# A change to a kernel

A Trainium2 kernel in raw Bass. Each change is traced through the code before it is run; then its result is given, and at the end why.

## The inputs

From the reference program:

~~~python
D_MODEL = 1024
BATCH = 1
SEQ = 256
DEPTH = 1
N_MEM = 256
EPS = 1e-6
S5_WIDTH = D_MODEL // 2
S5_GROUP = 16
S5_GROUPS = S5_WIDTH // S5_GROUP
S5_STATE = 64
DT_MIN = 1e-3
DT_MAX = 1e-1
M_WIDTH = D_MODEL // 2
M_HEADS = 4
M_HEAD_DIM = M_WIDTH // M_HEADS
M_CONV = 4
M_CHUNK = 128
X_HEADS = 4
X_HEAD_DIM = D_MODEL // X_HEADS
D_FF = ((8 * D_MODEL // 3 + 255) // 256) * 256
FFN_CONV = 3
IN_WIDTHS = (S5_WIDTH, M_WIDTH, M_WIDTH, M_WIDTH, M_WIDTH, M_HEADS, M_HEADS, 2 * D_MODEL)
IN_WIDTH = sum(IN_WIDTHS)
DEPTH_2 = 2
Q_BLOCK = 128
LN_EPS = 1e-5
RMS_EPS = 1e-5
N_BUCKETS = 32
MAX_DISTANCE = 2048
N_BIAS_COLS = 16
A_HEADS = 4
A_QK = 64
A_V = 128
B_PAIRS = ((128, 1), (512, 4), (2048, 16))
B_HEADS = 4
B_DIM = 64
C_HEADS = 8
C_KV_GROUPS = 2
C_DIM = 64
CMP_LEN = 32
CMP_STRIDE = 16
CMP_HIDDEN = 256
SLC_BLOCK = 64
SLC_TOP_N = 16
SLC_Q_CHUNK = 32
WIN_SIZE = 512
D_HEADS = 8
D_Q_LORA = 384
D_KV_LORA = 256
D_NOPE = 64
D_ROPE = 32
D_V = 64
ROPE_THETA = 10000.0
CONV_W = 3
def setup_inputs(seed=0):
    out = dict(first_inputs(seed))
    for name, value in second_inputs(seed + 1).items():
        if name != "x":
            out[name + "_2"] = value
    return out
def setup_inputs(seed=0):
    import zlib
    import numpy as np
    out = dict(_drawn_inputs(seed))
    spreads = {}
    factors = {'s5_lam_re': 64.0,
     's5_lam_im': 41.72,
     's5_b_re': 60.504,
     's5_b_im': 59.528,
     's5_c_re': 58.384,
     's5_c_im': 59.496,
     's5_log_dt': 43.184,
     's5_b_glu': 8.0,
     'm_conv_b': 8.0,
     'm_b_i': 8.0,
     'm_norm_g': 4.997,
     'b_gate': 8.0,
     'x_norm_g': 8.0,
     'mem_norm_g': 8.0,
     'f_norm_g': 3.629,
     'f_conv_b': 7.372,
     'ev_lambda_2': 3.395,
     'ev_subln_2': 8.0,
     'od_cmp_pe_2': 8.0,
     'od_q_norm_2': 8.0,
     'od_kv_norm_2': 8.0,
     'ffn_conv_b_2': 8.0}
    for name, (base, spread) in spreads.items():
        noise = np.random.default_rng([zlib.crc32(name.encode()), seed]).standard_normal(out[name].shape)
        drawn = base * np.exp(spread * noise) if base else spread * noise
        out[name] = jnp.asarray(drawn.astype(out[name].dtype))
    for name, factor in factors.items():
        out[name] = (out[name] * factor).astype(out[name].dtype)
    return out
~~~

## The kernel

This version passes the check below. Parts that the changes do not touch are left out, as marked.

~~~python
import math
from contextlib import ExitStack
import concourse.bass as bass
from concourse import mybir
F32 = mybir.dt.float32
F32R = mybir.dt.float32r
BF16 = mybir.dt.bfloat16
I32 = mybir.dt.int32
ACT = mybir.ActivationFunctionType
ALU = mybir.AluOpType
AX = mybir.AxisListType
P = 128
# ... lines 13 to 16 left out
FT = FF // P
FI = FT // 2
# ... lines 19 to 28 left out
WAY_OUT = (0, 1, 3, 2)
# ... lines 30 to 44 left out
class Sem:
# ... lines 46 to 50 left out
    def last(self):
# ... lines 52 to 64 left out
class Kernel:
    def __init__(self, nc, ins, out):
        self.nc, self.I, self.out = nc, ins, out
        self.T, self.A, self.V, self.G, self.S = nc.tensor, nc.scalar, nc.vector, nc.gpsimd, nc.sync
# ... lines 69 to 84 left out
        self.s_hi, self.s_lo, self.s_unit = sem("s_w_high"), sem("s_w_low"), sem("s_unit_done")
# ... lines 86 to 99 left out
    def setup_memory(self):
# ... lines 101 to 114 left out
        self.early = ExitStack()
        self.ring = self.early.enter_context(nc.sbuf_tensor("ring", [P, RING, SLOT], F32))
        self.memT = self.early.enter_context(nc.sbuf_tensor("memT", [P, KD, SEQ], F32))[:, :, :]
        self.ar = self.early.enter_context(nc.sbuf_tensor("arena", [P, 32 * 1024], F32))
# ... lines 119 to 142 left out
    def a1(self, ins):
        ins.then_inc(*self.s_act.inc())
        self.A.wait_ge(*self.s_act.last())
    def v1(self, ins):
        ins.then_inc(*self.s_dve.inc())
        self.V.wait_ge(*self.s_dve.last())
    def g1(self, ins):
        ins.then_inc(*self.s_pool.inc())
        self.G.wait_ge(*self.s_pool.last())
    def done(self, eng, ins, s):
        ins.then_inc(*s.inc())
        eng.wait_ge(*s.last())
# ... lines 155 to 159 left out
    def filled(self, mm, b, also=(), by=None):
        by = by or self.s_filled[b]
        mm.then_inc(*by.inc())
        return self.fill(b, by, also)
    def fill(self, b, by, also=()):
        self.fills[b] += 1
        f = (b, self.fills[b], by.last())
        for a in (b, *also):
# ... lines 168 to 286 left out
        I = self.I
# ... lines 288 to 309 left out
    def sync_loads(self):
        S, I = self.S, self.I
# ... lines 312 to 340 left out
        S.wait_ge(*self.s_vec.last())
    def sync_block1(self):
        S, I = self.S, self.I
# ... lines 344 to 360 left out
    def pe_unit(self, u, ready=None):
# ... lines 362 to 372 left out
        for hh in range(halves):
            b = self.next_bank()
            self.take(b)
            for j in range(2):
                o = self.ps[:, b, j * n:(j + 1) * n]
                for kk in range(k):
                    if ready is not None and j == 0 and kk % 2 == 0:
                        T.wait_ge(*ready[kk // 2])
                    for q, (w, x) in enumerate(pairs):
                        first, last = kk == 0 and q == 0, kk == k - 1 and q == len(pairs) - 1
                        if kind == "F":
                            mm = T.matmul(o, w[:, kk, hh * 256 + j * P:hh * 256 + (j + 1) * P], x[:, kk, :], start=first, stop=last)
                        else:
                            mm = T.matmul(o, x[:, kk, j * P:(j + 1) * P], w[:, kk, hh * 256:hh * 256 + n], start=first, stop=last)
# ... lines 387 to 415 left out
    def pe_block1(self):
# ... lines 417 to 420 left out
        T.wait_ge(*self.s_vec.last())
# ... lines 422 to 517 left out
    def pe_s5_c(self):
# ... lines 519 to 524 left out
        self.cn_fill = self.filled(mm, 3, also=(2,))
    def pe_s5_in(self, c4):
# ... lines 527 to 531 left out
        self.bu_fills.append(self.filled(mm, 3, also=(0, 1, 2)))
# ... lines 533 to 550 left out
    def pe_mlstm_rows(self):
# ... lines 552 to 556 left out
        self.ar_fill = self.filled(mm, 1, also=(0,))
    def pe_mlstm_scores(self):
# ... lines 559 to 572 left out
        self.qk_fill = self.filled(mm, 1, also=(0,))
    def pe_mlstm_turn(self):
# ... lines 575 to 580 left out
        self.c_fill = self.filled(mm, 3, also=(2,))
# ... lines 582 to 586 left out
        self.st_fill = self.filled(mm, 1, also=(0,))
# ... lines 588 to 736 left out
    def dve_block1(self):
# ... lines 738 to 748 left out
        V.wait_ge(*self.s_vec.last())
# ... lines 750 to 1020 left out
        G, I = self.G, self.I
# ... lines 1022 to 1084 left out
    def late_memory(self):
        self.early.close()
# ... lines 1087 to 1101 left out
        self.ar = self.sb("arena_late", [P, self.arena_cols])
        self.hparts = (self.hTr[:, 0], self.hTr[:, 1])
        self.att_at, self.bt_at = 0, self.arena_cols - NCLS * 256
    def late_units(self):
        I = self.I
# ... lines 1107 to 1110 left out
        def ffn(w_up, w_down, first, then=()):
            up, down = w_up.rearrange("(k p) n -> p k n", p=P), w_down.rearrange("(k p) n -> p k n", p=P)
            at, then = {}, list(then)
            def add(n, i):
                if n == "d":
                    lu.append(((2, D), lambda v: [(v, down[:, 2 * i:2 * i + 2, :])], 1, True))
                else:
                    c0 = 256 * (i + FI * (first if n == "a" else 1 - first))
# ... lines 1119 to 1121 left out
                add("a", i)
                add("b", i)
            for i in range(2, FI - 1):
                add("d", i - 2)
                add("a", i)
                if i in (4, 6, 8) and then:
                    then.pop(0)()
                add("b", i)
            for n, i in (("a", FI - 1), ("d", FI - 1), ("b", FI - 1), ("d", FI - 3), ("d", FI - 2)):
                add(n, i)
            return at
        def way_out(w, k=KD):
            at = {c: unit(w, c * 256, k) for c in WAY_OUT}
            return [at[c] for c in range(4)]
        wk = I["od_w_in_2"][0].rearrange("(k p) n -> p k n", p=P)
        self.u_wq = [unit(I["x_wq"][0], c * 256) for c in range(4)]
        self.u_wo = way_out(I["x_wo"][0])
        self.ev_order = [4, 5, 8, 0, 1, 2, 3, 6, 7, *range(9, 15)]
        at = {}
        def ev(c):
            at[c] = unit(I["ev_w_in_2"][0], c * 256)
        self.u_ffn = [ffn(I["f_w_up"][0], I["f_w_down"][0], 0, [lambda c=c: ev(c) for c in self.ev_order[0:3]])]
        for c in self.ev_order[3:]:
            ev(c)
        self.u_ev = [at[c] for c in range(15)]
        self.u_evo = way_out(I["ev_w_out_2"][0], 6)
        self.u_od = []
        def od(c, n):
            self.u_od.append(unit(I["od_w_in_2"][0], 1280 + c, per=n))
        self.u_ffn.append(ffn(I["ffn_w_up_2"][0], I["ffn_w_down_2"][0], 1,
                              [lambda c=c, n=n: od(c, n) for c, n in ((0, 256), (256, 256), (512, 184))]))
        self.u_kv = []
        for kv in range(2):
            lu.append(((KD, 256), lambda v, kv=kv: [
                (v[:, :, 64 * j:64 * j + 64], wk[:, :, 512 + 128 * kv + 64 * (j // 2):576 + 128 * kv + 64 * (j // 2)])
                for j in range(4)], 4, True))
            self.u_kv.append(len(lu) - 1)
        self.u_q, self.u_k, self.u_uq, self.u_cmp = [], [], [], []
        def queries(i):
            lu.append(((KD, 2, 2, 64), lambda v: [
                (v[:, :, m, g, :], wk[:, :, g * 256 + (2 * i + m) * 64:g * 256 + (2 * i + m) * 64 + 64])
                for m in range(2) for g in range(2)], 4, True))
            self.u_q.append(len(lu) - 1)
        def keys(i):
            lu.append(((KD, 256), lambda v, c0=768 + 128 * i: [
                (v[:, :, 128 * b:128 * b + 128], wk[:, :, c0 + 256 * b:c0 + 128 + 256 * b]) for b in range(2)], 2, True))
            self.u_k.append(len(lu) - 1)
        def compress(i):
            kv, half = divmod(i, 2)
            w1 = I["od_cmp_w1_2"][0, kv].rearrange("(j p) n -> p j n", p=P)
            lu.append(((8, 256), lambda v: [(v, w1[:, 8 * half:8 * half + 8, :])], 1, False))
            self.u_cmp.append(len(lu) - 1)
        queries(0)
        self.u_uq.append(unit(I["od_w_uq_2"][0], 0, 3, 512, False))
        queries(1)
        compress(0)
        keys(0)
        self.u_uq.append(unit(I["od_w_uq_2"][0], 512, 3, 256, False))
        keys(1)
        compress(1)
        self.u_uk = unit(I["od_w_uk_2"][0], 0, 2, 512, False)
        self.u_odo = [unit(I["od_w_out_2"][0], 0)]
        self.u_uv = unit(I["od_w_uv_2"][0], 0, 2, 512, False)
        compress(2)
        compress(3)
        at = {c: unit(I["od_w_out_2"][0], c * 256) for c in WAY_OUT[1:]}
        self.u_odo += [at[c] for c in range(1, 4)]
        self.u_ffn.append(ffn(I["ffn_w_up_2"][1], I["ffn_w_down_2"][1], 1))
        turns = [*self.u_wq]
        inner = [self.u_kv[0], self.u_kv[1], self.u_q[0], self.u_uq[0], self.u_q[1], self.u_cmp[0], self.u_uq[1], self.u_k[0],
                 self.u_cmp[1], self.u_k[1], self.u_uk, self.u_uv, self.u_cmp[2], self.u_cmp[3]]
        for out, ff, then in ((self.u_wo, self.u_ffn[0], [self.u_ev[c] for c in self.ev_order]),
                              (self.u_evo, self.u_ffn[1], self.u_od + inner), (self.u_odo, self.u_ffn[2], [])):
            turns += [out[c] for c in WAY_OUT]
            turns += [ff["a", 0], ff["b", 0], ff["a", 1], ff["b", 1]]
            for i in range(2, FI - 1):
                turns += [ff["d", i - 2], ff["a", i], ff["b", i]]
            turns += [ff["a", FI - 1], ff["b", FI - 1], ff["d", FI - 3], ff["d", FI - 2], ff["d", FI - 1]]
# ... lines 1200 to 1206 stand in the diff
            self.before[ff["d", FI - 1]] = out[WAY_OUT[2]]
            for u, place, last in zip(then, (8192, 12288, 16384), (ff["a", 0], ff["b", 0], None)):
                self.aside[u], self.before[u] = place, last
        self.split_no, self.slot, self.raw_count, self.frees = [], {}, [], {}
        sums, n_split, kept = [0] * RAW, 0, []
        for u, (_, _, n, split) in enumerate(lu):
            sums[u % RAW] += 16 * n
            self.raw_count.append(sums[u % RAW])
            self.split_no.append(n_split)
            if split:
                n_split += 1
                if u not in self.aside:
# ... lines 1219 to 1225 stand in the diff
            a = self.over[self.aside[u]]
            return a[:, 0, 0:n], a[:, 1, 0:n]
        s = self.slot[u]
        return self.w2p[:, s, 0, 0:n], self.w2p[:, s, 1, 0:n]
    def raw_view(self, u):
        dims = self.lu[u][0]
        return shaped(self.raw[:, u % RAW, 0:math.prod(dims)], dims)
    def raw_in(self, u):
        return self.s_raw[u % RAW].at(self.raw_count[u])
    def unit_done(self, u):
        return self.s_unit.at(self.turn[u] + 1)
    def sync_unit(self, u):
        S = self.S
        if u >= RAW:
            if self.lu[u - RAW][3]:
                S.wait_ge(*self.s_lo.at(2 * self.split_no[u - RAW] + 2))
            else:
                S.wait_ge(*self.unit_done(u - RAW))
        for dst, src in self.lu[u][1](self.raw_view(u)):
            S.dma_start(dst, src).then_inc(*self.s_raw[u % RAW].inc(16))
    def act_split(self, u):
        if u >= len(self.lu) or not self.lu[u][3]:
            return
        A, (high, _) = self.A, self.parts_of(u)
        h = math.prod(self.lu[u][0]) // 2
        A.wait_ge(*self.raw_in(u))
        if self.before.get(u) is not None:
            A.wait_ge(*self.unit_done(self.before[u]))
        for i in range(2):
            c = slice(i * h, (i + 1) * h)
            self.done(A, A.copy(high[:, c], self.raw[:, u % RAW, c]), self.s_hi)
    def dve_split(self, u):
        if u >= len(self.lu) or not self.lu[u][3]:
            return
        V, s, (high, low) = self.V, self.split_no[u], self.parts_of(u)
        h = math.prod(self.lu[u][0]) // 2
        for i in range(2):
            c = slice(i * h, (i + 1) * h)
            V.wait_ge(*self.s_hi.at(2 * s + i + 1))
            self.done(V, V.tensor_tensor(low[:, c], self.raw[:, u % RAW, c], high[:, c].bitcast(F32), ALU.subtract), self.s_lo)
    def act_freed(self, u):
        for v in self.frees[u]:
            self.act_split(v)
    def dve_freed(self, u):
        for v in self.frees[u]:
            self.dve_split(v)
    def pe_parts(self, u):
        s, dims = self.split_no[u], self.lu[u][0]
        self.T.wait_ge(*self.s_lo.at(2 * s + 2))
        return tuple(shaped(a, dims) for a in self.parts_of(u))
    def pe_ready(self, ready, tiles, kk):
        for t in tiles:
            i = 2 * t + kk // 4
            if ready[i] is not None:
                self.T.wait_ge(*ready[i])
                ready[i] = None
    def pe_late(self, u, kind, xT, ready=None, between=None, bank=None):
        T = self.T
        dims, _, _, split = self.lu[u]
        if split:
            wh, wl = self.pe_parts(u)
            if len(dims) == 4:
                wh, wl = (a.rearrange("p k m g c -> p k (m g c)") for a in (wh, wl))
            xh, xl = xT
            pairs = ((wh, xh), (wh, xl), (wl, xh)) if kind == "F" else ((wh, xh), (wl, xh), (wh, xl))
        else:
            T.wait_ge(*self.raw_in(u))
            pairs = ((self.raw_view(u), xT),)
        k = dims[0]
        halves, fills = max(1, math.prod(dims[1:]) // 256), []
        for hh in range(halves):
            b = self.next_bank() if bank is None else bank
            self.take(b)
            for j in range(2):
                o = self.ps[:, b, j * 256:(j + 1) * 256]
                if j and between is not None:
                    between()
                for kk in range(k):
                    if ready is not None:
                        self.pe_ready(ready, range(NT) if kind == "F" else (j,), kk)
                    for q, (w, x) in enumerate(pairs):
                        first, last = kk == 0 and q == 0, kk == k - 1 and q == len(pairs) - 1
                        if kind == "F":
                            mm = T.matmul(o, w[:, kk, hh * 256 + j * P:hh * 256 + (j + 1) * P], x[:, kk, :], start=first, stop=last)
                        else:
                            mm = T.matmul(o, x[:, kk, j * P:(j + 1) * P], w[:, kk, hh * 256:hh * 256 + 256], start=first, stop=last)
# ... lines 1312 to 1398 left out
    def dve_ln_tile(self, t):
# ... lines 1400 to 1402 left out
        if t == 0:
            for r in range(2):
                V.wait_ge(*self.s_rows[r].last())
# ... lines 1406 to 1415 left out
    def new_ffn(self, l, at):
        self.ff, self.ff_kind, self.ff_base = self.u_ffn[l], 1 if l == 0 else 2, FI * l
# ... lines 1418 to 1423 left out
    def pe_ffn(self, then=None):
        T = self.T
        self.up_fills = self.pe_first([self.ff["a", 0], self.ff["b", 0]], (256, 256))
# ... lines 1427 to 1434 left out
        for i in range(2, FI - 1):
# ... lines 1436 to 1438 left out
        self.pe_up("a", FI - 1)
        self.pe_up("b", FI - 1)
        self.pe_down(FI - 3)
# ... lines 1442 to 1452 left out
                    self.take(b)
                for kk in range(KD):
                    if t == 0 and j == len(units) - 1 and kk == turn_at:
                        self.pe_turned(2)
                    self.pe_ready(self.ready, (t,), kk)
                    for q, (w, x) in enumerate(((wh, xh), (wl, xh), (wh, xl))):
                        mm = T.matmul(self.ps[:, b, t * n[j]:(t + 1) * n[j]], x[:, kk, t * P:(t + 1) * P], w[:, kk, :],
                                      start=kk == 0 and q == 0, stop=kk == KD - 1 and q == 2)
                if t:
                    fills.append(self.filled(mm, b, by=self.s_unit))
            if t == 0:
                self.pe_turned(3)
        self.rot = 1
        return fills
    def up_bank(self, n, i):
        return 4 + 2 * (i % 2) + (n == "b")
    def pe_turn_unit(self, j, b):
        T = self.T
        self.take(b)
        for m in range(2):
            for t in range(NT):
                mm = T.transpose(self.ps[:, b, m * 256 + t * P:m * 256 + (t + 1) * P], self.upT[j][:, t, m * P:(m + 1) * P], self.ident)
        return self.filled(mm, b)
    def act_up_turn(self, f, j):
        self.A.wait_ge(*self.full(f))
        self.drain(self.A, self.A.copy(self.upT[j], self.bank2(f)), f)
    def pe_up(self, n, i, half=None):
        T, u = self.T, self.ff[n, i]
        b = self.up_bank(n, i)
        wh, wl = self.pe_parts(u)
        self.take(b)
        xh, xl = self.hparts
        for m in range(2) if half is None else (half,):
            for kk in range(KD):
                for q, (w, x) in enumerate(((wh, xh), (wh, xl), (wl, xh))):
                    mm = T.matmul(self.ps[:, b, m * 256:m * 256 + 256], w[:, kk, m * P:(m + 1) * P], x[:, kk, :],
                                  start=kk == 0 and q == 0, stop=kk == KD - 1 and q == 2)
        if half != 0:
            self.ff_fills[n, i] = self.filled(mm, b, by=self.s_unit)
    def pe_down(self, i):
        T = self.T
        self.pe_parts(self.ff["d", i])
        T.wait_ge(*self.gated(i))
        for tt in range(NT):
            for hf in range(2):
                mm = self.pe_down_bank(i, tt, hf)
        mm.then_inc(*self.s_unit.inc())
    def pe_down_bank(self, i, tt, hf, stop=False):
        wh, wl = (shaped(a, (2, D)) for a in self.parts_of(self.ff["d", i]))
        gh, gl = self.gTr[i % 2][:, 0], self.gTr[i % 2][:, 1]
        for m in range(2):
            for q, (g, w) in enumerate(((gh, wh), (gh, wl), (gl, wh))):
                mm = self.T.matmul(self.ps[:, 2 * tt + hf, :], g[:, m, tt * P:(tt + 1) * P], w[:, m, hf * 512:(hf + 1) * 512],
                                   start=False, stop=stop and m == 1 and q == 2, skip_group_check=True)
        return mm
    def pe_down_last(self, last):
        T, i = self.T, FI - 1
        self.y_fills = []
        for tt in range(NT):
            for d in (i - 1, i):
                if tt == 0:
                    self.pe_parts(self.ff["d", d])
                    T.wait_ge(*self.gated(d))
                for hf in range(2):
                    if tt == hf == 1 and d == i and not last:
                        self.pe_turned(0)
                    mm = self.pe_down_bank(d, tt, hf, stop=d == i)
                    if d == i:
                        self.y_fills.append(self.filled(mm, 2 * tt + hf, by=self.s_unit if tt == hf == 1 else None))
                    elif tt == hf == 1:
                        mm.then_inc(*self.s_unit.inc())
        if not last:
            self.pe_turned(1)
    def act_ffn(self, cols, out):
        self.act_freed(out[WAY_OUT[1]])
        self.act_freed(out[WAY_OUT[3]])
        for j, f in enumerate(self.up_fills):
            self.act_up_turn(f, j)
# ... lines 1531 to 1542 stand in the diff
                self.A.wait_ge(*self.unit_done(self.ff["d", i - 2]))
            self.act_high(i)
        self.act_ask(ACT.Sqrt)
    def act_conv(self, n, i, cols):
        A, f, y = self.A, self.ff_fills[n, i], self.y[i % 2][n == "b"]
        A.wait_ge(*self.full(f))
        if i >= 2:
            A.wait_ge(*self.gated(i - 2))
        bank = self.bank2(f)
        for m in range(2):
            ins = A.activation(y[:, m, :], bank[:, m, :], ACT.Identity, bias=cols("b", n, 2 * i + m), scale=cols(2, n, 2 * i + m))
            if m:
                self.done(A, ins, self.s_tap)
            else:
                self.a1(ins)
    def act_conv_b(self, i, cols):
        if self.ff_kind == 1:
            self.act_conv("b", i, cols)
    def act_gate(self, i):
        self.act_gelu(i)
        self.act_high(i)
    def act_gelu(self, i):
        y = self.y[i % 2][0]
        self.A.wait_ge(*self.drained(self.ff_fills["a", i]))
        self.done(self.A, self.A.activation(y, y, ACT.Gelu_apprx_tanh), self.s_gelu)
    def act_high(self, i):
        if self.ff_kind == 1:
            self.A.wait_ge(*self.s_prod.next("A"))
        else:
            self.A.wait_ge(*self.drained(self.ff_fills["b", i]))
        self.done(self.A, self.A.copy(self.gTr[i % 2][:, 0], self.g32[i % 2]), self.s_ghi)
    def dve_ffn(self, cols, out):
        self.dve_freed(out[WAY_OUT[1]])
        self.dve_freed(out[WAY_OUT[3]])
# ... lines 1577 to 1587 stand in the diff
    def dve_conv(self, n, i, cols):
        V, f, y = self.V, self.ff_fills[n, i], self.y[i % 2][n == "b"]
        bank = self.bank2(f)
        V.wait_ge(*self.s_tap.next("V"))
        for m in range(2):
            for d, tap in ((1, 1), (2, 0)):
                ins = V.scalar_tensor_tensor(y[:, m, d:SEQ], bank[:, m, 0:SEQ - d], cols(tap, n, 2 * i + m), y[:, m, d:SEQ],
                                             ALU.mult, ALU.add)
                if m == 1 and d == 2:
                    self.drain(V, ins, f)
                else:
                    self.v1(ins)
    def dve_conv_b(self, i, cols):
        if self.ff_kind == 1:
            self.dve_conv("b", i, cols)
    def dve_gate(self, i):
        V, p = self.V, i % 2
        y, g, fb = self.y[p], self.g32[p], self.ff_fills["b", i]
        V.wait_ge(*self.s_gelu.next("V"))
        if self.ff_kind == 1:
            self.done(V, V.tensor_tensor(g, y[0], y[1], ALU.mult), self.s_prod)
        else:
            V.wait_ge(*self.full(fb))
            ins = V.tensor_tensor(g, y[0], self.bank2(fb), ALU.mult)
            self.drain(V, ins, fb)
        V.wait_ge(*self.s_ghi.next("V"))
        self.done(V, V.tensor_tensor(self.gTr[p][:, 1], g, self.gTr[p][:, 0].bitcast(F32), ALU.subtract), self.s_g)
    def new_attention(self, groups):
        self.att = groups
        self.sc = [self.place(self.att_at + i * 1024, 1024) for i in range(2)]
        self.pt = [self.place(self.att_at + 2048 + i * 1024, 1024) for i in range(2)]
        self.nm, self.dn = ([self.sm(8) for _ in range(4)] for _ in range(2))
    def scores(self, i):
        return self.ps[:, 2 * (i % 2):2 * (i % 2) + 2, :].rearrange("p a n -> p (a n)")
    def pe_attention(self, quarters, start=0):
        n = len(self.att)
        for i in range(start, n + 1):
            if i < n:
                self.pe_turn(i)
            if i + 2 < n:
                self.pe_scores(i + 2)
            if i > start:
                self.pe_values(i - 1)
            for q, b in quarters.get(i, ()):
                self.pe_y(q, b)
    def pe_scores(self, i):
        g, p = self.att[i], i % 2
        self.take(2 * p, 2 * p + 1)
        S = self.scores(i)
        for c0, w, lhsTs, rhss in g["qk"]:
            for kk, (l, r) in enumerate(zip(lhsTs, rhss)):
                mm = self.T.matmul(S[:, c0:c0 + w], l, r, start=kk == 0, stop=kk == len(lhsTs) - 1)
        g["s"] = self.filled(mm, 2 * p + 1, also=(2 * p,))
    def pe_turn(self, i):
        g, bl = self.att[i], self.att[i]["blocks"]
        self.T.wait_ge(*self.drained(g["s"]))
        g["t"] = []
        for b0 in range(0, len(bl), 4):
            bank = 4 + b0 // 4
            self.take(bank)
            for j, (c0, w) in enumerate(bl[b0:b0 + 4]):
                mm = self.T.transpose(self.ps[0:w, bank, j * P:(j + 1) * P], self.sc[i % 2][:, c0:c0 + w], self.ident)
            g["t"].append(self.filled(mm, bank))
    def pe_values(self, i):
        g, p = self.att[i], i % 2
        kw = g["blocks"][0][1]
        self.take(6 + p)
        self.pe_wait_drained(g["t"])
        for c0, n, terms in g["pv"]:
            for kk, (b, r) in enumerate(terms):
                mm = self.T.matmul(self.ps[:, 6 + p, c0:c0 + n], self.pt[p][0:kw, b * P:(b + 1) * P], r,
                                   start=kk == 0, stop=kk == len(terms) - 1)
        g["o"] = self.filled(mm, 6 + p)
    def act_attention(self, quarters, start=0, also={}, made=1):
        n = len(self.att)
        for i in range(start, n + 1):
            if i < n:
                self.act_turned(i)
            if start + made <= i + 1 < n:
                self.act_exp(i + 1)
            if i in also:
                also[i]()
            for q in quarters.get(i, ()):
                self.act_y(q)
# ... lines 1672 to 1702 left out
    def dve_attention(self, quarters, start=0, also={}):
        n = len(self.att)
        for i in range(start, n + 1):
            if i < n:
                self.dve_turned(i)
            if i < n and self.att[i]["whole"]:
                self.dve_sum(i)
            if i + 2 < n:
                self.dve_max(i + 2)
            if i > start:
                self.dve_out(i - 1)
            if i in also:
                also[i]()
            for q in quarters.get(i, ()):
                self.dve_y(q)
# ... lines 1718 to 1782 left out
        S, rb = self.S, self.I["rel_bias_2"]
# ... lines 1784 to 1811 left out
    def pe_way_out(self, units, last):
        T, order = self.T, [units[c] for c in WAY_OUT]
        xh, xl = self.hparts
        self.out_fills = {}
        for t, j in ((None, 0), *((t, j) for t in range(NT) for j in (1, 2, 3))):
# ... lines 1817 to 1821 left out
            for tt in range(NT) if t is None else (t,):
                o = self.ps[:, b, 256 * tt:256 * tt + 256] if t is None else self.ps[:, b, 0:256]
                for kk in range(k):
                    if t is None and tt == 0 and kk == 4:
                        self.pe_y(*last)
# ... lines 1827 to 1859 left out
        c, f = columns[-1]
        self.done(self.A, self.act_square(t, c, w, f, scr, parts), self.s_ss)
        self.act_root(ss[:, t:t + 1])
    def dve_sumsq(self, t, parts, ss, eps):
        V = self.V
        V.wait_ge(*self.s_ss.next("V"))
        self.v1(V.tensor_reduce(ss[:, t:t + 1], parts[:, t, :], AX.X, ALU.add))
        self.dve_var(ss[:, t:t + 1], D, eps)
    def dve_rms_quarters(self, t, parts, ss, dst, row, s):
        V = self.V
        self.dve_sumsq(t, parts, ss, RMS_EPS_1)
        V.wait_ge(*self.s_std.next("V"))
        self.v1(V.reciprocal(ss[:, t:t + 1], ss[:, t:t + 1]))
        for h in range(2):
            c = slice(512 * h, 512 * h + 512)
            self.done(V, V.scalar_tensor_tensor(dst[:, t, c], self.X[:, t, c], ss[:, t:t + 1], row[:, c], ALU.mult, ALU.mult), s)
    def dve_add_chunk(self, c, f, alpha=None):
        V, xs = self.V, self.X[:, :, c * 256:(c + 1) * 256]
        V.wait_ge(*self.full(f))
        if alpha is None:
            self.drain(V, V.tensor_tensor(xs, xs, self.bank2(f), ALU.add), f)
        else:
            self.drain(V, V.scalar_tensor_tensor(xs, xs, alpha, self.bank2(f), ALU.mult, ALU.add), f)
            self.dve_stats(c, xs)
    def cross_attention(self):
        W, scr = self.place(6144, NT, D), self.place(18432, D)
        qT, y = self.place(4096, 8, SEQ), self.place(6144, NT, D)
        ss1, ss2, ss_f = self.sm(NT), self.sm(NT), self.sm(NT)
        sq = self.sm(NT * 4).rearrange("p (t c) -> p t c", t=NT)
        xrow = self.place(17408, D)
        W2, scr2 = self.place(0, NT, D), self.place(3072, D)
        qf = [None] * 4
        self.upT = [self.place(3072 + 512 * j, NT, 256) for j in range(2)]
        self.new_attention([self.cross_group(t, hp, qT, y) for hp in range(2) for t in range(NT)])
        self.new_y(y, [lambda g=g: self.drained(self.att[g]["o"]) for g in (0, 2, 1, 3)])
        self.bias_memory()
        T = self.T
        hf = self.next_norm(W, self.s_xn, 0)
        self.pe_out1()
        out1 = self.out_fills
        self.pe_bias_rows()
        q_fills = self.pe_first(self.u_wq[0:2], (256, 256))
        qf[0] = self.pe_turn_unit(0, 4)
        def second():
            qf[1] = self.pe_turn_unit(1, 5)
        qf[2] = self.pe_late(self.u_wq[2], "F", self.hparts, between=second)[0]
        self.pe_wait_drained(qf[0:2])
        self.pe_scores(0)
        qf[3] = self.pe_late(self.u_wq[3], "F", self.hparts)[0]
        self.pe_scores(1)
        self.pe_wait_drained(qf[2:4])
        self.pe_attention({2: [(0, 0)], 3: [(2, 1)], 4: [(1, 2)]})
        wf = self.next_norm(W2, self.s_xn, 4)
        self.pe_way_out(self.u_wo, (3, 3))
        self.new_ffn(0, 0)
        self.ev_hf = self.pe_ffn((self.X, self.s_final, 0))
        self.ev_fills = self.pe_first([self.u_ev[c] for c in self.ev_order[0:3]], (256, 256, 256), 0)
        S = self.S
        S.wait_ge(*self.split1_done(32))
        self.sync_unit(0)
        S.wait_ge(*self.full(self.eu_fills[31][-1]))
        for u in range(1, RAW):
            self.sync_unit(u)
        self.sync_bias_table()
        self.sync_bias_rows()
        for u in range(RAW, len(self.lu)):
            self.sync_unit(u)
        A = self.A
        self.act_ask(ACT.Sqrt)
        for u, last in zip(self.u_wq, (34, 35)):
            A.wait_ge(*self.split1_done(last))
            self.act_split(u)
        for t in range(NT):
            self.a1(self.act_square(t, 0, 256, self.eu_fills[32][0], scr, sq))
        self.act_rms_tile(0, 256, [(j, out1[0, j]) for j in (1, 2, 3)], scr, sq, ss1)
        for j in (1, 2):
            self.a1(self.act_square(1, j, 256, out1[1, j], scr, sq))
            self.act_quarter(hf, j - 1)
# ... lines 1938 to 1951 stand in the diff
        out = self.out_fills
        for t in range(NT):
            self.a1(self.act_square(t, WAY_OUT[0], 256, out[None, 0], scr2, sq))
        self.act_rms_tile(0, 256, [(WAY_OUT[j], out[0, j]) for j in (1, 2, 3)], scr2, sq, ss2)
        for j in (1, 2, 3):
            if j < 3:
                self.a1(self.act_square(1, WAY_OUT[j], 256, out[1, j], scr2, sq))
                self.act_quarter(wf, j - 1)
        self.act_rms_tile(1, 256, [(WAY_OUT[3], out[1, 3])], scr2, sq, ss2)
        self.act_quarter(wf, 2)
        self.act_quarter(wf, 3)
        def cols(tap, n, m):
            name, r = {0: ("f_conv_w01", 0), 1: ("f_conv_w01", 44), 2: ("f_conv_w2", 0), "b": ("f_conv_b", 0)}[tap]
            return self.col(name, m + FT * (n == "b") + r)
        self.act_ffn(cols, self.u_wo)
        ef, down = self.ev_hf, self.y_fills
        self.act_rms_tile(0, 512, [(h, down[h]) for h in range(2)], scr2, sq, ss_f)
        self.act_quarter(ef, 0)
        self.a1(self.act_square(1, 0, 512, down[2], scr2, sq))
        self.act_quarter(ef, 1)
        self.act_rms_tile(1, 512, [(1, down[3])], scr2, sq, ss_f)
        self.act_quarter(ef, 2)
        self.act_quarter(ef, 3)
        V = self.V
        self.dve_add_chunk(0, self.eu_fills[32][0])
        self.dve_split1(35)
        self.dve_bias_table()
        for u in self.u_wq[0:2]:
            self.dve_split(u)
        for j in (1, 2, 3):
            self.dve_add_tile(j, out1[0, j], 0)
        V.wait_ge(*self.s_xrow.at(16))
        self.dve_rms_quarters(0, sq, ss1, W, xrow, self.s_xn)
        for j in (1, 2):
            self.dve_add_tile(j, out1[1, j], 1)
            self.dve_quarter(hf, j - 1)
        self.dve_add_tile(3, out1[1, 3], 1)
# ... lines 1989 to 2003 stand in the diff
        for j in (1, 2, 3):
            self.dve_add_tile(WAY_OUT[j], out[0, j], 0)
        V.wait_ge(*self.s_rows[1].at(16))
        self.dve_rms_quarters(0, sq, ss2, W2, self.rowsb[:, 1, :], self.s_xn)
        for j in (1, 2):
            self.dve_add_tile(WAY_OUT[j], out[1, j], 1)
            self.dve_quarter(wf, j - 1)
        self.dve_add_tile(WAY_OUT[3], out[1, 3], 1)
        self.dve_rms_quarters(1, sq, ss2, W2, self.rowsb[:, 1, :], self.s_xn)
        self.dve_quarter(wf, 2)
        self.dve_quarter(wf, 3)
        self.dve_ffn(cols, self.u_wo)
        V.wait_ge(*self.s_rows[0].at(16))
        sq2 = sq[:, :, 0:2]
        self.dve_add_half(0)
        self.dve_add_half(1)
        self.dve_rms_quarters(0, sq2, ss_f, self.X, self.rowsb[:, 0, :], self.s_final)
        self.dve_add_half(2)
        self.dve_quarter(ef, 0)
        self.dve_quarter(ef, 1)
        self.dve_add_half(3)
        self.dve_rms_quarters(1, sq2, ss_f, self.X, self.rowsb[:, 0, :], self.s_final)
        self.dve_quarter(ef, 2)
        self.dve_quarter(ef, 3)
        G = self.G
        G.wait_ge(*self.s5sem["merged"].at(4))
        G.dma_start(xrow, self.I["x_norm_g"][0].partition_broadcast(P)).then_inc(*self.s_xrow.inc(16))
        self.pool_bias_rows()
        G.dma_start(self.place(20480, 4, 64), self.I["ev_lambda_2"][0].partition_broadcast(P)).then_inc(*self.s_lp.inc(16))
        self.G.wait_ge(*self.full(self.att[-1]["s"]))
        self.pool_rows(1, self.I["f_norm_g"][0])
        self.pool_rows(0, self.I["final_norm_g"])
    def cross_group(self, t, hp, qT, y):
        def out(ps, ri, f):
            o = y[:, t, hp * 512:hp * 512 + 512].rearrange("p (h d) -> p h d", h=2)
            self.drain(self.V, self.V.tensor_tensor(o, ps.rearrange("p (h d) -> p h d", h=2), bc(ri, 2, [P, 2, 256]), ALU.mult), f)
        h0 = 2 * hp
        return self.group(
            1 / 16, None,
            [(j * 256, 256, [qT[:, 2 * (h0 + j) + k, t * P:(t + 1) * P] for k in range(2)],
              [self.kX[:, 2 * (h0 + j) + k, :] for k in range(2)]) for j in range(2)],
            [(0, 256), (256, 256)], [(b * P, P) for b in range(4)],
            [(j * 256, 256, [(2 * j + kt, self.vX[:, kt, (h0 + j) * 256:(h0 + j + 1) * 256]) for kt in range(2)]) for j in range(2)], out)
    def even_layer(self):
        p = self.place
        qa, ka, va = p(4096, 8, SEQ), p(6144, 4, SEQ), p(7168, NT, 512)
        B = [[p(8192 + i * 2048, 4, SEQ), p(9216 + i * 2048, 2, SEQ), p(9728 + i * 2048, 2, SEQ)] for i in range(3)]
        y, sq = p(14336, NT, 768), p(17408, P)
        self.ev_tmp, lp = p(18944, 512).rearrange("p (h d) -> p h d", h=4), p(20480, 4, 64)
        self.lam, l2, ss = self.sm(1), self.sm(2), self.sm(8)
        self.lr = [self.sm(4) for _ in range(2)]
        groups = []
        for t in range(NT):
            for mp in range(2):
                groups.append(self.causal(
                    t, [mp * 4 + h for h in range(4)], lambda m: [qa[:, m, :]], lambda m: [ka[:, m // 2, :]],
                    (0, 4, self.BTl[:, 0:4, :]), 0.125, lambda m, kt: va[:, kt, (m % 4) * P:(m % 4 + 1) * P], P,
                    self.diff_out(t, mp, y)))
        for t in range(NT):
            step = 2 if t == 0 else 1
            for h0 in range(0, 4, step):
                groups.append(self.dilated_group(t, list(range(h0, h0 + step)), B, y))
        self.new_attention(groups)
        self.new_stats(4)
        self.new_y(y, [lambda: self.s_subln.at(1), lambda: self.drained(self.att[5]["o"]),
                       lambda: self.s_subln.at(2), lambda: self.drained(self.att[9]["o"])], 6)
        head = lambda tt, h: y[:, tt, h * P:(h + 1) * P]
        apart = lambda a: a.rearrange("p (m g) t -> p g m t", g=2)
        T = self.T
        first = self.ev_order[0:3]
        pf = dict(zip(first, self.ev_fills))
        banks = {6: 6, 7: 7, 9: 5, 10: 5, 11: 7, 12: 6, 13: 4, 14: 6}
        for c in self.ev_order[3:]:
            between = None
            if c == 14:
                def between():
                    self.pe_wait_drained([pf[12], pf[13]])
                    self.pe_scores(4)
# ... lines 2082 to 2103 left out
        self.act_freed(self.u_ffn[0]["d", FI - 3])
        self.act_freed(self.u_ffn[0]["d", FI - 2])
        for c in self.ev_order:
# ... lines 2107 to 2119 left out
            if c not in (*first, 14):
                self.act_freed(self.u_ev[c])
# ... lines 2122 to 2138 left out
        self.act_attention({8: [0], 9: [2, 1]}, 4, {5: lambda: self.act_split(self.u_evo[WAY_OUT[1]])})
        V = self.V
        self.dve_freed(self.u_ffn[0]["d", FI - 3])
        self.dve_freed(self.u_ffn[0]["d", FI - 2])
        for c in self.ev_order:
# ... lines 2144 to 2168 left out
            if c not in (*first, 14):
                self.dve_freed(self.u_ev[c])
# ... lines 2171 to 2192 left out
        self.dve_attention({8: [0], 9: [2, 1]}, 4, {4: lambda: normed(1), 6: lambda: self.dve_split(self.u_evo[WAY_OUT[1]])})
# ... lines 2194 to 2201 left out
        self.layer_tail(0, self.u_evo, [self.u_evo[WAY_OUT[2]]])
# ... lines 2203 to 2228 left out
    def layer_tail(self, l, units, after):
# ... lines 2230 to 2245 left out
        for u in after:
            self.act_split(u)
        self.act_ask(ACT.Sqrt)
        self.act_freed(units[WAY_OUT[0]])
# ... lines 2250 to 2255 left out
        for u in after:
            self.dve_split(u)
        self.dve_add_chunk(WAY_OUT[0], out[None, 0], ALPHA)
        self.dve_freed(units[WAY_OUT[0]])
        for j in (1, 2, 3):
            self.dve_add_tile(WAY_OUT[j], out[0, j], 0, ALPHA)
        self.dve_ln_tile(0)
        for j in (1, 2):
            self.dve_add_tile(WAY_OUT[j], out[1, j], 1, ALPHA)
            self.dve_quarter(hf, j - 1)
        self.dve_add_tile(WAY_OUT[3], out[1, 3], 1, ALPHA)
# ... lines 2267 to 2294 left out
    def odd_layer(self):
# ... lines 2296 to 2368 left out
        self.act_freed(self.u_ffn[1]["d", FI - 3])
        self.act_freed(self.u_ffn[1]["d", FI - 2])
# ... lines 2371 to 2374 left out
        self.act_split(self.u_q[0])
        self.act_drain_gain(cqf, cqT, "od_q_norm_2", kt=3)
        self.act_split(self.u_q[1])
        self.act_split(self.u_k[0])
        self.act_split(self.u_k[1])
# ... lines 2380 to 2383 left out
        self.act_split(self.u_odo[0])
# ... lines 2385 to 2389 left out
        self.act_attention({9: [0], 10: [1, 2]}, made=2)
        V = self.V
        self.dve_freed(self.u_ffn[1]["d", FI - 3])
        self.dve_freed(self.u_ffn[1]["d", FI - 2])
# ... lines 2394 to 2397 left out
        self.dve_split(self.u_q[0])
# ... lines 2399 to 2401 left out
        self.dve_split(self.u_q[1])
# ... lines 2403 to 2405 left out
        self.dve_split(self.u_k[0])
# ... lines 2407 to 2409 left out
        self.dve_split(self.u_k[1])
# ... lines 2411 to 2414 left out
        self.dve_split(self.u_odo[0])
# ... lines 2416 to 2433 left out
        self.dve_attention({9: [0], 10: [1, 2]})
# ... lines 2435 to 2443 left out
        self.layer_tail(1, self.u_odo, [self.u_odo[c] for c in WAY_OUT[1:3]])
# ... lines 2445 to 2567 left out
    def store(self):
        S, X = self.S, self.X
# ... lines 2570 to 2573 left out
        S.wait_ge(*self.s_out.last())
# ... lines 2575 to 2631 left out
~~~

## The check

Each version is built for the chip and then run in the instruction-level simulator with its race detector on. The run must end, and the outputs must be finite and agree with the reference within bounds. A version can fail by a data race, a semaphore race, a deadlock, NaN or inf, wrong values, a read of memory that it has not written, or a refusal by the build. The simulator fills memory that was never written with NaN and refuses most reads of bytes that still belong to an earlier tile.

## Change 1, to the kernel above

~~~diff
--- before.py
+++ after.py
@@ -1200,7 +1200,7 @@
             turns += then
         assert sorted(turns) == list(range(len(lu)))
         self.turn = {u: i for i, u in enumerate(turns)}
-        self.aside, self.before = {}, {}
+        self.aside, self.before = {self.u_wq[2]: 8192}, {self.u_ffn[0]["a", 0]: self.u_wq[2]}
         for out, ff, then in ((self.u_wo, self.u_ffn[0], [self.u_ev[c] for c in self.ev_order[0:3]]),
                               (self.u_evo, self.u_ffn[1], self.u_od), (self.u_odo, self.u_ffn[2], [])):
             self.aside.update({out[WAY_OUT[2]]: 4096, ff["a", 0]: 8192, ff["b", 0]: 12288, ff["d", FI - 1]: 4096})
@@ -1219,7 +1219,8 @@
                     self.slot[u] = len(kept) % 2
                     self.before[u] = last = kept[-2] if len(kept) >= 2 else None
                     kept.append(u)
-                self.frees.setdefault(last, []).append(u)
+                if u != self.u_wq[2]:
+                    self.frees.setdefault(last, []).append(u)
     def parts_of(self, u):
         n = math.prod(self.lu[u][0])
         if u in self.aside:
@@ -1531,12 +1532,16 @@
         self.act_conv("a", 0, cols)
         self.act_conv_b(0, cols)
         self.act_gate(0)
+        early = FI - 2 if self.ff_kind == 1 else None
         for i in range(1, FI):
-            self.act_freed(self.ff["a", i])
+            if i - 1 != early:
+                self.act_freed(self.ff["a", i])
             self.act_conv("a", i, cols)
             self.act_freed(self.ff["b", i])
             self.act_conv_b(i, cols)
             self.act_gelu(i)
+            if i == early:
+                self.act_freed(self.ff["a", i + 1])
             if i <= FI - 3:
                 self.act_freed(self.ff["d", i - 1])
             if i == FI - 1:
@@ -1577,11 +1582,15 @@
         self.dve_conv("a", 0, cols)
         self.dve_conv_b(0, cols)
         self.dve_gate(0)
+        early = FI - 2 if self.ff_kind == 1 else None
         for i in range(1, FI):
-            self.dve_freed(self.ff["a", i])
+            if i - 1 != early:
+                self.dve_freed(self.ff["a", i])
             self.dve_conv("a", i, cols)
             self.dve_freed(self.ff["b", i])
             self.dve_conv_b(i, cols)
+            if i == early:
+                self.dve_freed(self.ff["a", i + 1])
             if i <= FI - 3:
                 self.dve_freed(self.ff["d", i - 1])
             self.dve_gate(i)
@@ -1938,14 +1947,14 @@
         self.act_rms_tile(1, 256, [(3, out1[1, 3])], scr, sq, ss1)
         self.act_quarter(hf, 2)
         self.act_quarter(hf, 3)
+        self.act_split(self.u_wq[2])
         self.act_up_turn(q_fills[0], 0)
         self.act_freed(self.u_wq[0])
         self.act_up_turn(q_fills[1], 1)
-        for u in self.u_wq[1:3]:
-            self.act_freed(u)
+        self.act_freed(self.u_wq[1])
         self.act_exp(0)
         A.wait_ge(*self.unit_done(self.u_wq[3]))
-        self.act_attention({2: [0], 3: [2], 4: [1, 3]}, also={0: lambda: self.act_split(self.u_wo[WAY_OUT[1]])})
+        self.act_attention({2: [0], 3: [2], 4: [1, 3]}, also={0: lambda: self.act_freed(self.u_wq[3])})
         self.act_split(self.u_wo[WAY_OUT[2]])
         self.act_freed(self.u_wo[WAY_OUT[0]])
         self.act_ask(ACT.Sqrt)
@@ -1989,15 +1998,16 @@
         self.dve_rms_quarters(1, sq, ss1, W, xrow, self.s_xn)
         self.dve_quarter(hf, 2)
         self.dve_quarter(hf, 3)
+        self.dve_split(self.u_wq[2])
         self.dve_bias_rows()
         for c in range(4):
             if c == 3:
                 self.dve_max(0)
-            if c != 2:
-                self.dve_freed(self.u_wq[(0, 1, None, 2)[c]])
+            if c < 2:
+                self.dve_freed(self.u_wq[c])
             self.dve_evac(qf[c], qT[:, 2 * c:2 * c + 2, :])
         self.dve_max(1)
-        self.dve_attention({2: [0], 3: [2], 4: [1, 3]}, also={0: lambda: self.dve_split(self.u_wo[WAY_OUT[1]])})
+        self.dve_attention({2: [0], 3: [2], 4: [1, 3]}, also={0: lambda: self.dve_freed(self.u_wq[3])})
         self.dve_split(self.u_wo[WAY_OUT[2]])
         self.dve_add_chunk(WAY_OUT[0], out[None, 0])
         self.dve_freed(self.u_wo[WAY_OUT[0]])
~~~

### Trace

1. The diff, hunk by hunk.
- `aside` starts with `u_wq[2]` at 8192, and `before` makes the first FFN's `a0` follow `u_wq[2]`.
- `u_wq[2]` leaves `frees`. The two `w2p` slots shift by one from `u_wq[3]` on, because `u_wq[2]` is now aside.
- `act_ffn` and `dve_ffn`: for `ff_kind == 1`, `freed(a, FI-1)` moves from i = FI-1 to i = FI-2.
- ACT cross attention: `act_split(u_wq[2])` moves to after the last `act_quarter`. `act_freed(u_wq[2])` goes. `also[0]` becomes `act_freed(u_wq[3])`.
- DVE cross attention: the same, with `dve_split`/`dve_freed`.
- Semaphores touched: `s_hi`, `s_lo`, `s_raw`, `s_unit`.

2. Unit numbers. The units `u_wq` are 0 to 3. `way_out` creates chunks in the order `WAY_OUT = (0, 1, 3, 2)`, so `u_wo[0]`=4, `u_wo[1]`=5, `u_wo[3]`=6, `u_wo[2]`=7. FFN `a0`=8, `b0`=9, `a1`=10, `b1`=11. `out[WAY_OUT[2]]` is `u_wo[3]`, unit 6, aside at 4096. All of units 0 to 11 are taken as split, and the explicit split calls agree with that. `split_no` then equals the unit number here.

3. Slots and frees after the change. `self.before[u] = last = kept[-2] if len(kept) >= 2 else None` runs only for units not aside. The line `self.frees.setdefault(last, []).append(u)` stands outside that inner `if`, so an aside unit goes under the previous kept unit's `last`.
- kept grows 0, 1, 3, 4, 5, 7, 10, 11.
- 3 has last 0, 4 has last 1, and 5 has last 3. Unit 6 is aside, so `last` stays 3.
- 7 has last 4, and 8 and 9 (aside) also go under 4.
- Result: frees[0]=[3], frees[1]=[4], frees[3]=[5, 6], frees[4]=[7, 8, 9], frees[5]=[10], frees[7]=[11].
The inclusion of aside units is intended elsewhere: 8 and 9 have no other printed split call.

4. Does `u_wq[2]` at 8192 collide with `a0`? `act_split(8)` waits `unit_done(2)` through `before[8]`, and the aside branch never overwrites that entry. The DVE's low write waits on that ACT copy through `s_hi`. The attention buffers occupy 0 to 4096, `qT` 4096 to 6144 and `y` 6144 to 8192, so the printed places in this phase leave 8192 to 12288 alone. The mapping `self.over` is left out. On the printed lines this suspicion closes.

5. Is the split order before attention kept? ACT does 0, 1 in its loop, then 2, then frees[0]=3, then frees[1]=4. DVE does 0, 1, 2, 3, 4 in the same order. The counts run `s_hi` 1 to 10 and `s_lo` 1 to 10, matching `2 * s + i + 1`. Unit 4 waits `unit_done(1)`, and PE finishes unit 1 in `pe_first` with no need of unit 4. No cycle appears here.

6. FFN reorder, FI = 11, early = 9 for kind 1. The tail of `lu` is a9, b9, a10, d10 (aside), b10, d8, d9. That gives frees[a9]=[a10, d10], frees[b9]=[b10], frees[a10]=[d8]. At i=9 ACT runs freed(a9), freed(b9), gelu, then freed(a10), so the order is a10, d10, b10, d8, as in `lu`. At i=10 the test `i - 1 != early` skips the second call. The wait for a10's completion needs bank 4, last used by a8, whose conv is past. `pe_up("a", 10)` itself waits only on its weights and that bank. DVE keeps the same unit order. This place split-counts correctly, and each unit appears once.

7. Is every unit split once in cross attention? `also={0: lambda: self.act_freed(self.u_wq[3])}` runs `for v in self.frees[u]: self.act_split(v)` over [5, 6]. The next line after attention, an unchanged one, is `self.act_split(self.u_wo[WAY_OUT[2]])`, which is unit 6 again. DVE does the same: `dve_freed(u_wq[3])` splits 5 and 6, then `dve_split(u_wo[WAY_OUT[2]])` splits 6 again. The old code called `act_split(u_wo[WAY_OUT[1]])`, unit 5 alone, at that point, so unit 6 was split once.

8. Do waits make the second split harmless? Counts:
- The first split of 6 takes `s_hi` to 14 and `s_lo` to 14. The second takes both to 16.
- On the second pass ACT waits `raw_in(6)`, which is already met.
- DVE waits `s_hi.at(13)` and `at(14)`, both met by the first pass. DVE may thus read `high` while ACT's second copy writes it. Nothing printed orders the two, and the engines are independent processors (the Trainium skill, architecture page).
- `sync_unit(6 + RAW)` waits only `s_lo.at(14)`, met by the first pass. Its DMA rewrites `raw[:, 6 % RAW]` while both engines read that slot the second time. No wait ahead of that DMA covers those reads.
- `pe_parts(6)` waits `s_lo.at(14)`, so PE may read unit 6's parts while the second split rewrites them.

9. Does the excess fade? Unit 7 has split_no 7, and DVE waits `s_hi` 15 and 16, which the repeat of 6 supplies. `pe_parts(7)` waits `s_lo` 16, also supplied by the repeat. PE can therefore read slot 1 before unit 7 is written there. Every later unit stays two counts ahead, so reads of weights and reuse of raw slots lose their protection for the rest of the kernel.

10. Placement of the early split. If `over[4096]` lies at arena 4096 to 8192, as its numbers suggest, the first split of 6 at attention step 0 also covers `qT` and `y` while `pe_scores(2)` and `pe_scores(3)` still need `qT`. `over` is left out, so this is secondary; step 8 does not need it.

11. Deadlock: extra increments only loosen `wait_ge`, so none follows. A semaphore race: `s_hi` is incremented by ACT and `s_lo` by DVE, each in queue order, so the counters themselves stay ordered. Wrong or stale weights may follow, but the unordered accesses come first. The FFN hunk and the 8192 hunk hold; the double split of unit 6 is met on every schedule. The forecast is a data race, first on unit 6's high part or its raw slot.

Verdict before the run: it fails with a data race (chance of passing: 4 in 100).

### Result

The version failed with a data race.

~~~text
RaceCondition: Single-core race (core 0)
WRITE(parts4096) without proper synchronization with prior op READ(arena_late) which is PE instruction #1291, but this WRITE is only synchronized with PE instructions through #1290.
Prior Instruction I-2822 :  PE Matmult wait:S[s_drained1]>=10 out=[dt.float32@ps_set:[[4096, 128], [1, 256]]] in=[dt.float32@rowsb_set+1024:[[2048, 128], [1, 256]], dt.float32@arena_late_set+5120:[[26368, 128], [1, 128]]] start_tensor_calc=True stop_tensor_calc=False tile_size=(128, 128) tile_position=(0, 0) 
Current Instruction I-5137 : ACT TensorCopy wait:S[s_w_high]>=13 out=[dt.float32r@parts4096_set+1024:[[4096, 128], [1, 1024]]] in=[dt.float32@raw_set+1024:[[6144, 128], [1, 1024]]]  update:S[s_w_high]++1
~~~

## Trying a fix

Steps 7 and 10 found it. `act_freed(self.u_wq[3])` also splits unit 6 at attention step 0. `s_w_high` >= 13 marks its second half; `parts4096` covers `arena_late` 5120, where `qT` is still read. Splitting unit 5 alone cures ACT and DVE.

~~~diff
--- before.py
+++ after.py
@@ -1955,5 +1955,5 @@
         self.act_exp(0)
         A.wait_ge(*self.unit_done(self.u_wq[3]))
-        self.act_attention({2: [0], 3: [2], 4: [1, 3]}, also={0: lambda: self.act_freed(self.u_wq[3])})
+        self.act_attention({2: [0], 3: [2], 4: [1, 3]}, also={0: lambda: self.act_split(self.u_wo[WAY_OUT[1]])})
         self.act_split(self.u_wo[WAY_OUT[2]])
         self.act_freed(self.u_wo[WAY_OUT[0]])
@@ -2008,5 +2008,5 @@
             self.dve_evac(qf[c], qT[:, 2 * c:2 * c + 2, :])
         self.dve_max(1)
-        self.dve_attention({2: [0], 3: [2], 4: [1, 3]}, also={0: lambda: self.dve_freed(self.u_wq[3])})
+        self.dve_attention({2: [0], 3: [2], 4: [1, 3]}, also={0: lambda: self.dve_split(self.u_wo[WAY_OUT[1]])})
         self.dve_split(self.u_wo[WAY_OUT[2]])
         self.dve_add_chunk(WAY_OUT[0], out[None, 0])
~~~

Unit 6 is then split once, after attention, when the `qT` reads are over, and `s_hi` and `s_lo` again rise by two per unit. Unit 5 still waits for unit 3, the previous holder of its slot. The early split of unit 2 at 8192 and the moved split in the first FFN stay. Left-out users of the arena at 8192 and the shifted slots are the remaining risk, a modest one. Chance of passing: 87 in 100.

The patched version passed the check.

The pass confirms that splitting unit 5 alone at attention step 0, on ACT and DVE, ends the report; it was not run on a chip. The patch cures the fault, with no wait added. It gives up only the use of the `frees` list there; the 8192 place and the first FFN's moved split stay. The DVE hunk and the end of the double split were not tested apart.

## Why change 1 failed

The deciding rule, from the code: an aside unit has no slot of its own to wait for, and `before` holds no entry for `u_wo[3]`, so only the point of its split call protects its place. Before the change that call stood after `act_attention` and `dve_attention`, when `qT` had been read. A chip is exposed too: by the Trainium skill's architecture page engines run independently, so weights can replace queries before PE reads them.

The trace in hindsight. The forecast was right, but by a wrong cause: the double split was ranked first. Step 3 found unit 6 in `frees[3]`, step 7 carried it to the new call, and step 10 held the reported fault.

- Step 10, "this is secondary": the run stopped on this pair, PE's read of `qT` against the split's write.
- Step 11, "first on unit 6's high part or its raw slot": the report came already in the first split, before any repeat, and names PE's read of `qT`. The double split itself is in the code; only its rank was wrong.

Step 10 rested on the left-out `over`; the message settles that mapping. The excess counts of steps 8 and 9 follow from the code but were not run to a report; the patched version splits unit 6 once and lacks them. Its pass supports steps 4 to 6 in the simulator.

To carry over. When an explicit split call is replaced by one over a `frees` list, list every unit in it, aside ones included. For each, check who still reads its destination at the new call point before weighing the effect of a later repeat.
